# Rework of the PEER tail: split of the late expert values between TensorE and VectorE, the two final norms, and the pacing of early values and weight copies

A Trainium2 kernel in raw Bass, reviewed for correctness before it was run.

## The reference

~~~python
import jax, jax.numpy as jnp
from jax import lax
import numpy as np
D_MODEL = 2048
BATCH = 1
SEQ = 256
DEPTH = 1
MIX_WIDTH = D_MODEL
POOL_WIDTH = MIX_WIDTH // 2
POOL_WINDOWS = (2, 4, 8, 16)
POOL_GROUP = POOL_WIDTH // len(POOL_WINDOWS)
FOX_WIDTH = MIX_WIDTH - POOL_WIDTH
FOX_HEADS = 8
FOX_HEAD_DIM = FOX_WIDTH // FOX_HEADS
Q_BLOCK = 128
IN_COLS = POOL_WIDTH + 3 * FOX_WIDTH + FOX_HEADS
N_MEM = 256
XATTN_HEADS = 4
XATTN_HEAD_DIM = D_MODEL // XATTN_HEADS
PEER_HEADS = 8
PEER_KEYS = 128
PEER_EXPERTS = PEER_KEYS * PEER_KEYS
PEER_QUERY_DIM = 256
PEER_HALF = PEER_QUERY_DIM // 2
PEER_TOPK = 16
PEER_TOKEN_CHUNK = 128
EPS = 1e-6
kernel_name = "hymba_pool_fox_peer_layer"
def rms_norm(x, g):
    xf = x.astype(jnp.float32)
    y = xf * lax.rsqrt(jnp.mean(xf * xf, axis=-1, keepdims=True) + EPS)
    return (y * g.astype(jnp.float32)).astype(x.dtype)
def causal_window_mean(x, w):
    S = x.shape[1]
    cs = jnp.pad(jnp.cumsum(x.astype(jnp.float32), axis=1), ((0, 0), (1, 0), (0, 0)))
    upper = cs[:, 1:]
    lower = jnp.pad(cs, ((0, 0), (w - 1, 0), (0, 0)))[:, :S]
    count = jnp.minimum(jnp.arange(S) + 1, w).astype(jnp.float32)[None, :, None]
    return ((upper - lower) / count).astype(x.dtype)
def pool_mixer(a, pool_w, pool_scale):
    B, S, _ = a.shape
    groups = a.reshape(B, S, len(POOL_WINDOWS), POOL_GROUP)
    diffs = jnp.stack([causal_window_mean(groups[:, :, i], w) - groups[:, :, i]
                       for i, w in enumerate(POOL_WINDOWS)], axis=2)
    y = jnp.einsum('bsgc,gcd->bsgd', diffs, pool_w).reshape(B, S, POOL_WIDTH)
    return y * pool_scale
def forgetting_attention(q, k, v, f_logit):
    B, S, H, Dh = q.shape
    c = jnp.cumsum(jax.nn.log_sigmoid(f_logit.astype(jnp.float32)), axis=1).transpose(0, 2, 1)
    qh = q.transpose(0, 2, 1, 3) * (Dh ** -0.5)
    kh = k.transpose(0, 2, 1, 3)
    vh = v.transpose(0, 2, 1, 3)
    outs = []
    for start in range(0, S, Q_BLOCK):
        end = start + Q_BLOCK
        s = jnp.einsum('bhqd,bhkd->bhqk', qh[:, :, start:end], kh[:, :, :end]).astype(jnp.float32)
        s = s + c[:, :, start:end, None] - c[:, :, None, :end]
        causal = jnp.arange(end)[None, :] <= jnp.arange(start, end)[:, None]
        s = jnp.where(causal, s, -jnp.inf)
        p = jax.nn.softmax(s, axis=-1).astype(vh.dtype)
        outs.append(jnp.einsum('bhqk,bhkd->bhqd', p, vh[:, :, :end]))
    o = jnp.concatenate(outs, axis=2)
    return o.transpose(0, 2, 1, 3).reshape(B, S, H * Dh)
def memory_cross_attention(h, m, wq, wk, wv, wo):
    B, S, D = h.shape
    M = m.shape[1]
    q = (h @ wq).reshape(B, S, XATTN_HEADS, XATTN_HEAD_DIM)
    k = (m @ wk).reshape(B, M, XATTN_HEADS, XATTN_HEAD_DIM)
    v = (m @ wv).reshape(B, M, XATTN_HEADS, XATTN_HEAD_DIM)
    s = jnp.einsum('bshd,bmhd->bhsm', q, k).astype(jnp.float32) * (XATTN_HEAD_DIM ** -0.5)
    p = jax.nn.softmax(s, axis=-1).astype(v.dtype)
    o = jnp.einsum('bhsm,bmhd->bshd', p, v).reshape(B, S, D)
    return o @ wo
def peer_ffn(h, w_query, sub_keys, expert_u, expert_v):
    B, S, D = h.shape
    q = (h @ w_query).reshape(B, S, PEER_HEADS, 2, PEER_HALF)
    scores = jnp.einsum('bshcd,hckd->bshck', q, sub_keys).astype(jnp.float32)
    s_top, i_top = lax.top_k(scores, PEER_TOPK)
    cand = s_top[..., 0, :, None] + s_top[..., 1, None, :]
    cand_idx = i_top[..., 0, :, None] * PEER_KEYS + i_top[..., 1, None, :]
    cand = cand.reshape(B, S, PEER_HEADS, PEER_TOPK * PEER_TOPK)
    cand_idx = cand_idx.reshape(B, S, PEER_HEADS, PEER_TOPK * PEER_TOPK)
    best, pos = lax.top_k(cand, PEER_TOPK)
    expert_idx = jnp.take_along_axis(cand_idx, pos, axis=-1)
    gate = jax.nn.softmax(best, axis=-1).astype(h.dtype)
    T = B * S
    n_chunks = T // PEER_TOKEN_CHUNK
    K = PEER_HEADS * PEER_TOPK
    xs = h.reshape(n_chunks, PEER_TOKEN_CHUNK, D)
    idx = expert_idx.reshape(n_chunks, PEER_TOKEN_CHUNK, K)
    gs = gate.reshape(n_chunks, PEER_TOKEN_CHUNK, K)
    def chunk_fn(args):
        xc, ic, gc = args
        u = jnp.take(expert_u, ic, axis=0)
        act = jax.nn.gelu(jnp.einsum('ckd,cd->ck', u, xc), approximate=False)
        vv = jnp.take(expert_v, ic, axis=0)
        return jnp.einsum('ck,ckd->cd', gc * act, vv)
    out = lax.map(chunk_fn, (xs, idx, gs))
    return out.reshape(B, S, D)
def setup_inputs(seed: int = 0) -> dict:
    key = jax.random.key(seed)
    ks = jax.random.split(key, 24)
    n = jax.random.normal
    D = D_MODEL
    f32 = jnp.float32
    return {
        "x": n(ks[0], (BATCH, SEQ, D), f32),
        "mem": n(ks[1], (BATCH, N_MEM, D), f32),
        "mix_norm": 1.0 + 0.05 * n(ks[2], (DEPTH, D), f32),
        "w_in": n(ks[3], (DEPTH, D, IN_COLS), f32) * D ** -0.5,
        "b_forget": 3.0 + 0.1 * n(ks[4], (DEPTH, FOX_HEADS), f32),
        "pool_w": n(ks[5], (DEPTH, len(POOL_WINDOWS), POOL_GROUP, POOL_GROUP), f32) * POOL_GROUP ** -0.5,
        "pool_scale": 1.0 + 0.1 * n(ks[6], (DEPTH, POOL_WIDTH), f32),
        "w_out": n(ks[7], (DEPTH, MIX_WIDTH, D), f32) * MIX_WIDTH ** -0.5,
        "xattn_norm": 1.0 + 0.05 * n(ks[8], (DEPTH, D), f32),
        "mem_norm": 1.0 + 0.05 * n(ks[9], (DEPTH, D), f32),
        "xattn_wq": n(ks[10], (DEPTH, D, D), f32) * D ** -0.5,
        "xattn_wk": n(ks[11], (DEPTH, D, D), f32) * D ** -0.5,
        "xattn_wv": n(ks[12], (DEPTH, D, D), f32) * D ** -0.5,
        "xattn_wo": n(ks[13], (DEPTH, D, D), f32) * D ** -0.5,
        "peer_norm": 1.0 + 0.05 * n(ks[14], (DEPTH, D), f32),
        "peer_wq": n(ks[15], (DEPTH, D, PEER_HEADS * PEER_QUERY_DIM), f32) * D ** -0.5,
        "peer_sub_keys": n(ks[16], (DEPTH, PEER_HEADS, 2, PEER_KEYS, PEER_HALF), f32) * PEER_HALF ** -0.5,
        "peer_u": n(ks[17], (DEPTH, PEER_EXPERTS, D), f32) * D ** -0.5,
        "peer_v": n(ks[18], (DEPTH, PEER_EXPERTS, D), f32) * 0.3,
        "final_norm": 1.0 + 0.05 * n(ks[19], (D,), f32),
    }
def reference(x, mem, mix_norm, w_in, b_forget, pool_w, pool_scale, w_out,
              xattn_norm, mem_norm, xattn_wq, xattn_wk, xattn_wv, xattn_wo,
              peer_norm, peer_wq, peer_sub_keys, peer_u, peer_v, final_norm):
    B, S, _ = x.shape
    h = x
    for l in range(DEPTH):
        a = rms_norm(h, mix_norm[l])
        proj = a @ w_in[l]
        o0 = POOL_WIDTH
        a_pool = proj[..., :o0]
        q = proj[..., o0:o0 + FOX_WIDTH].reshape(B, S, FOX_HEADS, FOX_HEAD_DIM)
        k = proj[..., o0 + FOX_WIDTH:o0 + 2 * FOX_WIDTH].reshape(B, S, FOX_HEADS, FOX_HEAD_DIM)
        v = proj[..., o0 + 2 * FOX_WIDTH:o0 + 3 * FOX_WIDTH].reshape(B, S, FOX_HEADS, FOX_HEAD_DIM)
        f_logit = proj[..., o0 + 3 * FOX_WIDTH:] + b_forget[l]
        y_pool = pool_mixer(a_pool, pool_w[l], pool_scale[l])
        y_fox = forgetting_attention(q, k, v, f_logit)
        h = h + jnp.concatenate([y_pool, y_fox], axis=-1) @ w_out[l]
        m = rms_norm(mem, mem_norm[l])
        h = h + memory_cross_attention(rms_norm(h, xattn_norm[l]), m,
                                       xattn_wq[l], xattn_wk[l], xattn_wv[l], xattn_wo[l])
        h = h + peer_ffn(rms_norm(h, peer_norm[l]), peer_wq[l], peer_sub_keys[l], peer_u[l], peer_v[l])
    return rms_norm(h, final_norm)
_drawn_inputs = setup_inputs
def setup_inputs(seed=0):
    import zlib
    import numpy as np
    out = dict(_drawn_inputs(seed))
    spreads = {}
    factors = {'b_forget': 24.424, 'xattn_norm': 5.683, 'mem_norm': 4.429, 'peer_norm': 6.705}
    for name, (base, spread) in spreads.items():
        noise = np.random.default_rng([zlib.crc32(name.encode()), seed]).standard_normal(out[name].shape)
        drawn = base * np.exp(spread * noise) if base else spread * noise
        out[name] = __import__('jax').numpy.asarray(drawn.astype(out[name].dtype))
    for name, factor in factors.items():
        out[name] = (out[name] * factor).astype(out[name].dtype)
    return out
~~~

## The kernel before

This version passed the check below.

Parts that the change does not touch are left out, as marked.

~~~python
import concourse.bass as bass
from concourse import mybir
from contextlib import ExitStack
class Steps:
    def __init__(self, engine, semaphore, passed=None):
        self.engine, self.semaphore, self.passed, self.n = engine, semaphore, passed, 0
    def __call__(self, instruction, apart=False):
        instruction.then_inc(self.semaphore, 1)
        self.n, self.steps = self.n + 1, self.steps + 1
        self.engine.wait_ge(self.semaphore, self.n)
        if apart:
            self.engine.sem_inc(self.passed, 1)
    steps = 0
    def enter(self, i, per_turn):
        self.start, self.steps, self.per_turn = self.n, 0, per_turn
        self.n = i * per_turn + self.start
    def leave(self, turns):
        assert self.steps == self.per_turn, (self.steps, self.per_turn)
        self.n = self.start + turns * self.per_turn
def hybrid_layer(
    nc: bass.Bass, x, mem, mix_norm, w_in, b_forget, pool_w, pool_scale, w_out, xattn_norm, mem_norm,
    xattn_wq, xattn_wk, xattn_wv, xattn_wo, peer_norm, peer_wq, peer_sub_keys, peer_u, peer_v,
    final_norm, out,
):
    F32, F32R, BF16, U32 = mybir.dt.float32, mybir.dt.float32r, mybir.dt.bfloat16, mybir.dt.uint32
    ALU, ACT, AX = mybir.AluOpType, mybir.ActivationFunctionType, mybir.AxisListType
    P = 128
    S, D = x.shape[1], x.shape[2]
    TT = S // P
    KT = D // P
    PW = pool_scale.shape[1]
    FH = b_forget.shape[1]
    FD = (D - PW) // FH
    WINDOWS = (2, 4, 8, 16)
    GT = PW // len(WINDOWS) // P
    XH = 4
    XT = D // XH // P
    XSCALE, FSCALE = float(D // XH) ** -0.5, float(FD) ** -0.5
    PH = peer_sub_keys.shape[1]
    KEYS = peer_sub_keys.shape[3]
    TOP = 16
    EPS = 1e-6
    LOW, MASKED = -3.0e38, -1.0e30
    assert TT == 2 and FD == P and XT == 4 and KEYS == P and S == mem.shape[1]
    CW, KC = 512, 2
    CH = KT // KC
    RING = 4
    HALF = CH // 2
    CT = CW // P
    assert HALF == RING
    ITEMS = {}
# ... lines 52 to 55 left out
    LAST = at - 1
    T_IN = (PW + 2 * (D - PW)) // CW
    GROUPS = TT * PH
# ... lines 59 to 61 left out
    KB = 1024
# ... lines 63 to 77 left out
    SLOTS = 3 * RING
# ... lines 79 to 115 left out
    DENSE = 48
    WHOLE = 2
    FROM = KEYS - DENSE
    WB = 8
    BATCHES = P // WB
    HS = TOP * PH
# ... lines 122 to 124 left out
    VS = 4
# ... lines 126 to 138 left out
    NG = 4 * KT + PW // P
    gain_rows = put("gain_rows", [NG, P], F32)
    gains = put("gains", [P, NG], F32)
    G_MIX, G_MEM, G_X, G_PEER, G_POOL = 0, KT, 2 * KT, 3 * KT, 4 * KT
# ... lines 143 to 186 left out
    with ExitStack() as ctx:
        acc = ctx.enter_context(nc.psum_tensor("acc", [P, 2, 2, CW], F32))
        misc = ctx.enter_context(nc.psum_tensor("misc", [P, 4, CW], F32))
        def sem(name):
            return ctx.enter_context(nc.semaphore(name))
# ... lines 192 to 228 left out
        HW = CW // 2
        WKC = KC * CW // HW
        FIRST = ITEMS["peer"][0]
# ... lines 232 to 236 left out
        PAIRS = KT // 2
# ... lines 238 to 242 left out
        PC = CH * ITEMS["peer"][1]
        TILE0 = PH * TOP
        def v_slot(i):
            return v_parts[i // 2][:, i % 2, :]
        def u_index(n):
# ... lines 248 to 251 left out
        def u_before(n):
            return max((i for i in range(n) if u_index(i) == u_index(n)), default=None)
        def last_dot(slot):
            return max(n for n in range(GROUPS * TOP) if u_index(n) == slot)
        def scatters(p, k):
            if p < PH or k < 2:
                return range(0)
            if p < GROUPS - WHOLE:
                b = 3 * (p - PH) + (k - 8) // 3
                return range(b, b + 1) if k in (8, 11, 14) and b < BATCHES else range(0)
            b = BATCHES + 8 * (p - GROUPS + WHOLE)
            return range(b + (k - 2) * 8 // 14, b + (k - 1) * 8 // 14)
        def u_turn(n):
            return sum(u_index(i) == u_index(n) for i in range(n + 1))
        LATE = TILE0 - TOP
        def by_pe(m):
            return m >= LATE and m % 2 == 1
        def late_turn(m):
            return TILE0 + (m - LATE) // 2
        def added_before(m):
            return sum(not by_pe(i) for i in range(m))
        FIRST_V = 4
        def v_share(p):
            if p < 2:
                return range(0, FIRST_V * p)
            if p < PH:
                return range(FIRST_V + 6 * (p - 2), FIRST_V + 6 * (p - 1))
            at = FIRST_V + 6 * (PH - 2) + 11 * (p - PH)
            return range(at, min(at + 11, TILE0))
        def taken(p, k):
            n = len(v_share(p))
            return n if k >= TOP else sum(TOP * i + n < k * n for i in range(n))
        def late_slot(m):
            return (m + 4) % V2S
        def score_batch(b):
            return (b * HW, HW) if b < 2 else ((b - 1) * CW, CW)
        @block.sync
        def _(sp):
            def item(n, w, i, first=False, chunks=range(CH)):
                for j in chunks:
                    if not (first and j < RING):
                        sp.wait_ge((lo_even, lo_odd)[j % 2], n * HALF + (j // 2 - 1))
                    sp.dma_start(raw[:, j % RING, :, :],
                                 w[:, j * KC:(j + 1) * KC, bass.ts(i, CW)]).then_inc(raw_landed[j % RING], 16)
            for t in range(TT):
                sp.dma_start(h[:, t, :], x[0, t * P:(t + 1) * P, :]).then_inc(x_landed[t], 16)
            n0, _ = ITEMS["in"]
            item(n0, w_in_r, 0, first=True, chunks=range(1))
            for v, r in ((mix_norm, G_MIX), (mem_norm, G_MEM), (xattn_norm, G_X), (peer_norm, G_PEER), (pool_scale, G_POOL)):
                v2 = v.rearrange("o (k p) -> (o k) p", p=P)
# ... lines 302 to 342 left out
            for t in range(DENSE):
# ... lines 344 to 348 left out
                if t == 8:
                    sp.wait_ge(dot_done, GROUPS * TOP)
                    sp.dma_start(final_gain[:, :], final_norm.rearrange("(o d) -> o d", o=1).to_broadcast([P, D])).then_inc(fgain_landed, 16)
            for c in range(TT):
                for half in range(2):
                    sp.wait_ge((y_scaled, y_ready)[half], c + 1)
                    cols = slice(half * D // 2, (half + 1) * D // 2)
                    sp.dma_start(out[0, c * P:(c + 1) * P, cols], y_out[:, 1 - c, cols]).then_inc(out_landed, 16)
            sp.wait_ge(out_landed, 16 * 2 * TT)
        @block.gpsimd
        def _(pool):
# ... lines 360 to 402 left out
            def gather_v(n, slot, landed):
                last = FROM * KEYS - 1 if n // TOP < GROUPS - WHOLE else KEYS * KEYS - 1
                nc.gpsimd.indirect_dma_start(
                    out=v_slot(slot), out_offset=None, in_=v_rows,
                    in_offset=bass.IndirectOffsetOnAxis(ap=idx[:, n // TOP, n % TOP:n % TOP + 1], axis=0),
                    bounds_check=last, oob_is_err=False).then_inc(landed, 16)
            pool.wait_ge(routed, 1)
            pool.wait_ge(chunk_used, ITEMS["peer"][0] * CH)
            for k in range(TOP):
                gather_u(0, k)
            def first_values(n):
                if n >= VS:
                    pool.wait_ge(v_used, n - VS + 1)
                elif n == 2:
                    pool.wait_ge(peer_used, PC - CH)
# ... lines 418 to 430 left out
            for m in range(TILE0):
                slot = late_slot(m)
                if m >= V2S and by_pe(m - V2S):
                    pool.wait_ge(v_used, late_turn(m - V2S) + 1)
                elif m >= V2S:
                    pool.wait_ge(v_added, added_before(m - V2S + 1))
                elif slot < VS:
                    pool.wait_ge(v_used, TILE0 - VS + slot + 1)
                else:
                    pool.wait_ge(dot_done, GROUPS * TOP)
                gather_v(TILE0 + m, slot, late_landed[slot])
        @block.scalar
        def _(act):
            def high_parts(n, half, first=False, chunks=None):
                for j in chunks or range(half * HALF, half * HALF + HALF):
                    act.wait_ge(raw_landed[j % RING], n * (2 * 16) + 16 * (j // RING + 1))
                    if not first:
                        act.wait_ge(chunk_used, n * CH + (j - RING + 1))
                    nc.scalar.activation(w_hi[:, j % RING, :, :], raw[:, j % RING, :, :], ACT.Copy).then_inc(hi_done, 1)
            def square_sums(src, i, before, fresh=False):
                for t in range(TT):
                    if not fresh:
                        act.wait_ge(squares, before * TT + (t - 1))
                    nc.scalar.activation(junk[:, t, :], src(t), ACT.Square, accum_out=sq[:, t, bass.ds(i, 1)]).then_inc(squares, 1)
            def root(k):
                act.wait_ge(var_ready, k)
# ... lines 457 to 467 left out
            act.wait_ge(x_landed[1], 16)
            nc.scalar.activation(normed[:, 1, D // 2:], h[:, 1, D // 2:], ACT.Square, accum_out=sq[:, 1, 1:2]).then_inc(x_squared, 1)
            act.wait_ge(table_ready, 1)
            root(1)
# ... lines 472 to 539 left out
            for f in range(FH):
                if f == FH // 2:
                    high_parts(n0 + 1, 1)
                for t in range(TT):
                    part = foxs[:, f, t * P:(2 * t + 1) * P]
                    nc.scalar.activation(part, part, ACT.Exp, bias=fneg[:, f, t:t + 1], scale=FSCALE,
                                         accum_out=fsum[:, f, t:t + 1]).then_inc(fexp_done, 1)
            high_parts(n0 + 2, 0)
            high_parts(n0 + 2, 1)
# ... lines 549 to 575 left out
            def x_exps(i):
                q = i % 2
                for t in range(TT):
                    act.wait_ge(xneg_ready, i * TT + t + 1)
                    nc.scalar.activation(xp[:, i, t, :], misc[:, 2 * q + t, 0:S], ACT.Exp, bias=xneg[:, q, t:t + 1],
                                         scale=xfac[:, t:t + 1], accum_out=xsum[:, q, t:t + 1]).then_inc(xexp_done, 1)
            residual_items("out", t2_hi, G_X, PAIR0["h1"], 4)
            n0, items = ITEMS["q"]
# ... lines 584 to 600 left out
            def gate_exp(g):
                act.wait_ge(nbest_ready, g + 1)
                nc.scalar.activation(exps[:, :], best[:, :], ACT.Exp, bias=neg_best[:, 0:1],
                                     accum_out=exp_sum[:, 0:1]).then_inc(gexp_done, 1)
            def diagonals(ns):
                for n in ns:
                    act.wait_ge(wts_ready, n // TOP + 1)
                    if n >= 4:
                        act.wait_ge(v_used, n - 3)
                    nc.scalar.activation(diag[:, n % 4, :], ident[:, :], ACT.Copy,
                                         scale=low_wts[:, n // TOP, n % TOP:n % TOP + 1]).then_inc(diag_ready, 1)
            def late_diagonal(m):
                n = late_turn(m)
                act.wait_ge(v_used, n - 3)
                nc.scalar.activation(diag[:, n % 4, :], ident[:, :], ACT.Copy,
                                     scale=low_wts[:, PH + m // TOP, m % TOP:m % TOP + 1]).then_inc(diag_ready, 1)
            def weights_T(b):
                c, t = b // BATCHES, b % BATCHES * WB
                act.wait_ge(wT_done, b + 1)
                nc.scalar.activation(wT[c][:, :, t:t + WB], acc[:, 0, b % 2, 0:WB * DENSE].rearrange("p (t x) -> p x t", x=DENSE),
                                     ACT.Copy).then_inc(wT_copied, 1)
            def key_one_hots(b):
                t, q, rows = b % BATCHES * WB, b % 2, HS if b < BATCHES else HS - WHOLE * TOP
                act.wait_ge(lists_copied, b // BATCHES + 1)
                if b >= 2:
                    act.wait_ge(wT_done, b - 1)
# ... lines 627 to 631 left out
                nc.scalar.activation(hotA[0:rows, q, :, :], hotA[0:rows, q, :, :], ACT.Relu, scale=-2.0, bias=1.0).then_inc(key_hot, 1)
            def gelu(g, q, c):
                act.wait_ge(dots_summed, g + 1)
                nc.scalar.activation(acts[:, q, :], dot_sums[:, q, :], ACT.Gelu, scale=rstd[:, c:c + 1]).then_inc(gelu_done, 1)
            def period(p):
                share = v_share(p)
                for k in range(TOP):
                    diagonals(share[taken(p, k):taken(p, k + 1)])
                    if k == 2 and p in (PH, GROUPS - WHOLE):
                        key_one_hots(0 if p == PH else BATCHES)
                    if k == 5 and p + 1 < GROUPS:
                        gate_exp(p + 1)
                    for b in scatters(p, k):
                        if (b + 1) % BATCHES:
                            key_one_hots(b + 1)
                        weights_T(b)
                gelu(p, p % 2, p // PH)
            def finish(c):
                for i in range(4):
                    act.wait_ge(y_added, 4 * c + i + 1)
                    if c or i >= 2:
                        act.wait_ge(y_squared, 4 * c + i - 1)
                    nc.scalar.activation(junk[:, i % 2, :], y_sum[:, c, i * CW:(i + 1) * CW], ACT.Square,
                                         accum_out=sq[:, c, i:i + 1]).then_inc(y_squared, 1)
                act.wait_ge(y_var, c + 1)
                nc.scalar.activation(rt[:, c:c + 1], ss[:, c:c + 1], ACT.Sqrt).then_inc(y_root, 1)
                act.wait_ge(y_rstd, c + 1)
                nc.scalar.activation(y_out[:, 1 - c, 0:D // 2], y_out[:, 1 - c, 0:D // 2], ACT.Copy, scale=rstd[:, c:c + 1]).then_inc(y_scaled, 1)
            def evacuate_queries(i):
                act.wait_ge(peer_used, i * CH + CH)
                if i >= 2:
                    act.wait_ge(ps_done, TT * i)
                if i == 0:
                    nc.scalar.activation(pq[:, 0, CT // 2:, :], acc[:, 1, 0, :].rearrange("p (c s) -> p c s", s=S), ACT.Copy).then_inc(acc_free, 1)
                    return
                nc.scalar.activation(pq[:, i % 2, :, :], acc[:, (i + 1) % 2, :, :].rearrange("p b (c s) -> p (b c) s", s=S),
                                     ACT.Copy).then_inc(acc_free, 1)
            def peer_scores(b):
                at, width = score_batch(b)
# ... lines 671 to 675 left out
            act.wait_ge(peer_used, HALF)
            nc.scalar.activation(pq[:, 0, 0:2, P:S], acc[:, 0, 1, 0:2 * P].rearrange("p (c s) -> p c s", s=P), ACT.Copy).then_inc(head_read, 1)
            act.wait_ge(rstd_ready, 4)
            act.wait_ge(ps_done, 2)
            at, width = score_batch(0)
            nc.scalar.activation(scores[:, 1, at:at + width], misc[:, 1, 0:width], ACT.Copy, scale=rstd[:, 1:2]).then_inc(second_scores, 1)
            gate_exp(0)
            evacuate_queries(0)
            peer_scores(1)
            evacuate_queries(1)
            peer_scores(2)
            gate_exp(1)
            evacuate_queries(2)
            peer_scores(3)
            gelu(0, 0, 0)
            gate_exp(2)
            evacuate_queries(items - 1)
            peer_scores(items)
            diagonals(v_share(1))
            gelu(1, 1, 0)
            for p in range(2, GROUPS):
                period(p)
            nc.scalar.activation(warm[:, :], zeros[:, 0:1], ACT.Sqrt).then_inc(table_ready, 1)
            act.wait_ge(wts_ready, GROUPS)
            for m in range(LATE + 1, TILE0, 2):
                if m == LATE + 5:
                    finish(0)
                late_diagonal(m)
            finish(1)
        @block.vector
        def _(dve):
            step = Steps(dve, dve_step, passed=passed)
            def low_parts(n, half, chunks=None):
                for j in chunks or range(half * HALF + 1, half * HALF + HALF, 2):
                    dve.wait_ge(hi_done, n * CH + (j + 1))
                    nc.vector.tensor_tensor(w_lo[:, j % RING, :, :], raw[:, j % RING, :, :],
                                            w_hi[:, j % RING, :, :].bitcast(F32), ALU.subtract).then_inc(lo_odd, 1)
            def reciprocal_root(k, sums):
                if sums is not None:
                    dve.wait_ge(squares, sums)
                    step(nc.vector.tensor_reduce(ss[:, :], sq[:, :, :], AX.X, ALU.add))
                nc.vector.tensor_scalar(ss[:, :], ss[:, :], 1.0 / D, EPS, ALU.mult, ALU.add).then_inc(var_ready, 1)
                dve.wait_ge(root_ready, k)
                nc.vector.reciprocal(rstd[:, :], rt[:, :]).then_inc(rstd_ready, 1)
# ... lines 720 to 728 left out
            def evacuate(n, q, dst):
                dve.wait_ge(chunk_used, n * CH + CH)
                nc.vector.tensor_copy(dst, acc[:, q, :, :]).then_inc(acc_free, 1)
            def transposed(q):
                return acc[:, q, :, :].rearrange("p b (c s) -> p (b c) s", s=S)
# ... lines 734 to 747 left out
            for half in range(2):
                cols = slice(half * D // 2, (half + 1) * D // 2)
                nc.vector.tensor_scalar(normed[:, 0, cols], h[:, 0, cols], rstd[:, 0:1], None, ALU.mult).then_inc(normed_ready[0], 1)
            dve.wait_ge(gains_T, 1)
            nc.vector.tensor_copy(gains[:, :], misc[:, 3, 0:NG]).then_inc(gains_ready, 1)
# ... lines 753 to 779 left out
            step(nc.vector.tensor_scalar(fz[:, :], misc[0:FH, 0, 0:S], bf[:, 0:1], None, ALU.add))
            nc.vector.scalar_tensor_tensor(fa[:, :], fz[:, :], -1.0, fz[:, :], ALU.mult, ALU.max).then_inc(fa_ready, 1)
            dve.wait_ge(fa_ready, 1)
            step(nc.vector.tensor_scalar(fz[:, :], fz[:, :], 0.0, None, ALU.min))
# ... lines 784 to 821 left out
            def score_max(u):
                f, t = u // TT, u % TT
                dve.wait_ge(qk_done, u + 1)
                nc.vector.tensor_tensor_reduce(
                    out=foxs[:, f, t * P:(2 * t + 1) * P], in0=misc[:, u % 2, 0:(t + 1) * P], in1=mask[:, (1 - t) * P:2 * P],
                    scale=1.0, scalar=LOW, op0=ALU.add, op1=ALU.max, accum_out=fmax[:, f, t:t + 1]).then_inc(qk_read, 1)
            def mem_lo(p):
                pair_lo(tr_hi, PAIRS + p + 1, mem_bank(p), t2_hi, t2_lo, 2 * p, G_MEM)
# ... lines 830 to 838 left out
            low_parts(T_IN + 1, 0, chunks=(3,))
            nc.vector.tensor_scalar(normed[:, 0, :], normed[:, 0, :], rstd[:, 0:1], None, ALU.mult).then_inc(normed_ready[0], 1)
            for j in range(CH):
                score_max(CH + j)
# ... lines 843 to 848 left out
            dve.wait_ge(qk_read, FH * TT)
            nc.vector.tensor_scalar(fneg[:, :, :], fmax[:, :, :], -FSCALE, None, ALU.mult).then_inc(fneg_ready, 1)
            mem_lo(3)
            evacuate(T_IN + 1, 1, foxv[:, :, CW:2 * CW])
# ... lines 853 to 906 left out
            def residual_items(name, hi, lo, gain, pair0):
                n0, items = ITEMS[name]
                for i in range(items):
# ... lines 910 to 919 left out
                    nc.vector.tensor_tensor(hs[:, i % 2, :, :], acc[:, i % 2, :, :], h[:, :, i * CW:(i + 1) * CW],
                                            ALU.add).then_inc(acc_free, 1)
                    if n0 + i + 1 < FIRST:
                        low_parts(n0 + i + 1, 0, chunks=(3,))
# ... lines 924 to 928 left out
            def x_max(i):
                q = i % 2
                for t in range(TT):
                    dve.wait_ge(xs_done, i * TT + t + 1)
                    step(nc.vector.tensor_reduce(xmax[:, q, t:t + 1], misc[:, 2 * q + t, 0:S], AX.X, ALU.max))
                    nc.vector.tensor_scalar(xneg[:, q, t:t + 1], xmax[:, q, t:t + 1], xfac[:, t:t + 1], -1.0,
                                            ALU.mult, ALU.mult).then_inc(xneg_ready, 1)
            def x_norm(i):
                q = i % 2
                for t in range(TT):
                    dve.wait_ge(xexp_done, i * TT + t + 1)
                    step(nc.vector.reciprocal(xrec[:, q, t:t + 1], xsum[:, q, t:t + 1]))
                    nc.vector.tensor_scalar(xp[:, i, t, :], xp[:, i, t, :], xrec[:, q, t:t + 1], None,
                                            ALU.mult).then_inc(xp_ready, 1)
            residual_items("out", t2_hi, t2_lo, G_X, PAIR0["h1"])
            n0, items = ITEMS["q"]
# ... lines 945 to 976 left out
            dve.wait_ge(head_done, 1)
            nc.vector.tensor_copy(pq[:, 0, 0:2, 0:P], acc[:, 0, 0, 0:2 * P].rearrange("p (c s) -> p c s", s=P)).then_inc(head_read, 1)
            at, width = score_batch(0)
            dve.wait_ge(ps_done, 1)
            nc.vector.tensor_scalar(scores[:, 0, at:at + width], misc[:, 0, 0:width], rstd[:, 0:1], None, ALU.mult).then_inc(first_scores, 1)
            dve.wait_ge(first_scores, 1)
            def top16(rows):
# ... lines 984 to 1002 left out
            def route_experts(g):
                c = g // PH
                nc.vector.tensor_scalar(neg_best[:, :], best[:, 0:1], -1.0, None, ALU.mult).then_inc(nbest_ready, 1)
                nc.vector.tensor_scalar(ab[:, 0, :], pos[:, :], 4, None, ALU.logical_shift_right)
                step(nc.vector.tensor_scalar(ab[:, 1, :], pos[:, :], TOP - 1, None, ALU.bitwise_and))
# ... lines 1008 to 1014 left out
                nc.vector.scalar_tensor_tensor(idx[:, g, :], lists[:, 0, c, at], float(KEYS), lists[:, 1, c, at],
                                               ALU.mult, ALU.add).then_inc(routed, 1)
            def gates(g):
                dve.wait_ge(gexp_done, g + 1)
                step(nc.vector.reciprocal(exp_rec[:, :], exp_sum[:, :]))
                step(nc.vector.tensor_scalar(gate[:, g % 4, :], exps[:, :], exp_rec[:, 0:1], None, ALU.mult))
            def sum_dots(g, q):
                dve.wait_ge(dot_done, g * TOP + TOP)
                nc.vector.tensor_tensor(dot_sums[:, q, :], dots[:, q, 0, :], dots[:, q, 1, :], ALU.add).then_inc(dots_summed, 1)
            def weights(g):
                c, at = g // PH, slice(g % PH * TOP, (g % PH + 1) * TOP)
                dve.wait_ge(gelu_done, g + 1)
                step(nc.vector.tensor_tensor(lists[:, 2, c, at], acts[:, g % 2, :], gate[:, g % 4, :], ALU.mult))
                nc.vector.scalar_tensor_tensor(low_wts[:, g, :], lists[:, 0, c, at], float(FROM if g < GROUPS - WHOLE else KEYS), lists[:, 2, c, at],
                                               ALU.is_lt, ALU.mult).then_inc(wts_ready, 1)
            def take_lists(c):
                dve.wait_ge(lists_done, c + 1)
                rows = HS if c == 0 else HS - WHOLE * TOP
                if c:
                    dve.wait_ge(key_hot, BATCHES)
                    dve.wait_ge(hot_ready, BATCHES)
                nc.vector.tensor_copy(listsT[0:rows, :, :].rearrange("p a t -> p (a t)"), acc[0:rows, 1, 0, 0:3 * P]).then_inc(lists_copied, 1)
            def one_hots(b):
                t, q, rows = b % BATCHES * WB, b % 2, HS if b < BATCHES else HS - WHOLE * TOP
                if b >= 2:
                    dve.wait_ge(wT_done, b - 1)
                dve.wait_ge(lists_copied, b // BATCHES + 1)
                step(nc.vector.tensor_tensor(hotB[0:rows, q, :, :], listsT[0:rows, 0, t:t + WB].unsqueeze(2).to_broadcast([rows, WB, DENSE]),
                                             keys[0:rows, FROM:].unsqueeze(1).to_broadcast([rows, WB, DENSE]), ALU.is_equal))
                nc.vector.tensor_tensor(hotB[0:rows, q, :, :], hotB[0:rows, q, :, :],
                                        listsT[0:rows, 2, t:t + WB].unsqueeze(2).to_broadcast([rows, WB, DENSE]),
                                        ALU.mult).then_inc(hot_ready, 1)
            def dot_products(g, q, c, ks, first=False):
                for k in ks:
                    n = g * TOP + k
# ... lines 1050 to 1054 left out
                    nc.vector.tensor_tensor_reduce(out=product[:, D // 2:], in0=u_slot(n)[:, D // 2:], in1=hn[:, c, D // 2:], scale=1.0, scalar=0.0,
                                                   op0=ALU.mult, op1=ALU.add, accum_out=dots[:, q, 1, k:k + 1]).then_inc(dot_done, 1)
            def period(g):
                q, c, more = g % 2, g // PH, g + 1 < GROUPS
# ... lines 1059 to 1066 left out
                for k in range(2, TOP):
                    for b in scatters(g, k):
                        one_hots(b)
                    dot_products(g, q, c, range(k, k + 1))
                    if k == 3 and more:
                        route_pairs(g + 1)
                    if k == 5 and more:
                        route_experts(g + 1)
                    if k == 9 and more:
                        gates(g + 1)
                sum_dots(g, q)
            def add_values(m):
                dve.wait_ge(late_landed[late_slot(m)], 16 * (m // V2S + 1))
                if m:
                    dve.wait_ge(v_added, added_before(m))
                nc.vector.scalar_tensor_tensor(y_sum[:, 1, :], v_slot(late_slot(m)), low_wts[:, PH + m // TOP, m % TOP:m % TOP + 1],
                                               (y_sum if m else h)[:, 1, :], ALU.mult, ALU.add).then_inc(v_added, 1)
            def finish(c):
                dve.wait_ge(y_done, c + 1)
                for i in range(4):
                    cols = slice(i * CW, (i + 1) * CW)
                    if c == 0:
                        ins = nc.vector.tensor_tensor(y_sum[:, c, cols], misc[:, i, :], h[:, c, cols], ALU.add)
                    else:
                        ins = nc.vector.tensor_tensor(y_sum[:, c, cols], acc[:, i // 2, i % 2, :], y_sum[:, c, cols], ALU.add)
                    ins.then_inc(y_added, 1)
                dve.wait_ge(fgain_landed, 16)
                dve.wait_ge(y_added, 4 * c + 4)
                step(nc.vector.tensor_tensor(y_out[:, 1 - c, 0:D // 2], y_sum[:, c, 0:D // 2], final_gain[:, 0:D // 2], ALU.mult))
                dve.wait_ge(y_squared, 4 * (c + 1))
                step(nc.vector.tensor_reduce(ss[:, c:c + 1], sq[:, c, :], AX.X, ALU.add))
                nc.vector.tensor_scalar(ss[:, c:c + 1], ss[:, c:c + 1], 1.0 / D, EPS, ALU.mult, ALU.add).then_inc(y_var, 1)
                dve.wait_ge(y_root, c + 1)
                nc.vector.reciprocal(rstd[:, c:c + 1], rt[:, c:c + 1]).then_inc(y_rstd, 1)
                dve.wait_ge(y_rstd, c + 1)
                nc.vector.scalar_tensor_tensor(y_out[:, 1 - c, D // 2:D], y_sum[:, c, D // 2:D], rstd[:, c:c + 1], final_gain[:, D // 2:D],
                                               ALU.mult, ALU.mult).then_inc(y_ready, 1)
            def route(g):
                route_keys(g)
                route_pairs(g)
                route_experts(g)
            route(0)
            dot_products(0, 0, 0, range(0, 4), first=True)
            gates(0)
# ... lines 1111 to 1120 left out
            route_keys(2)
            dot_products(1, 1, 0, range(9, 11))
            route_pairs(2)
            dot_products(1, 1, 0, range(11, 13))
            route_experts(2)
            dot_products(1, 1, 0, range(13, 15))
            gates(2)
            dot_products(1, 1, 0, range(15, TOP))
            sum_dots(1, 1)
            for g in range(2, GROUPS):
                period(g)
            for m in range(TILE0):
                if m == 3:
                    weights(GROUPS - 1)
                if m == LATE:
                    finish(0)
                if not by_pe(m):
                    add_values(m)
            dve.wait_ge(v_added, added_before(TILE0))
            finish(1)
        @block.tensor
        def _(pe):
            def chunk_ready(n, j):
                pe.wait_ge((lo_even, lo_odd)[j % 2], n * HALF + (j // 2 + 1))
            def products(n, q, hi, lo, turned, between={}, ready=None):
                pe.wait_ge(acc_free, n + 1)
                for j in range(CH):
                    if ready is not None:
                        pe.wait_ge(ready[0], ready[1] + j + 1)
                    chunk_ready(n, j)
                    s = j % RING
                    for kk in range(KC):
                        kt = j * KC + kk
                        first, last = kt == 0, kt == KT - 1
                        if turned:
# ... lines 1156 to 1179 left out
            pe.wait_ge(small_landed, 16 * 5)
            nc.tensor.transpose(misc[:, 3, 0:NG], gain_rows[:, :], ident[0:NG, 0:NG]).then_inc(gains_T, 1)
            pe.wait_ge(normed_ready[0], 1)
            pe.wait_ge(normed_ready[1], 1)
            pe.wait_ge(gains_ready, 1)
            def normed_pair(p, wait0=None):
# ... lines 1186 to 1188 left out
                transposes(p, p % 4, lambda t, kk: normed[:, t, (2 * p + kk) * P:(2 * p + kk + 1) * P],
                           None if wait0 is None else tr_lo, (wait0 or 0) + p)
            for p in range(4):
                normed_pair(p)
# ... lines 1193 to 1206 left out
            def fox_scores(u):
# ... lines 1208 to 1216 left out
                nc.tensor.matmul(o, sel_r[:, f, :], cum_hi[:, 0:keys], start=False, stop=False)
                nc.tensor.matmul(o, sel_r[:, f, :], cum_lo[:, 0:keys], start=False, stop=True).then_inc(qk_done, 1)
            def pool_products(g):
                pe.wait_ge(diff_ready, len(WINDOWS))
# ... lines 1221 to 1253 left out
            def fox_values(j):
# ... lines 1255 to 1262 left out
                if j:
# ... lines 1264 to 1268 left out
                    nc.tensor.matmul(misc[:, 2 + e % 2, P:S], foxv[:, 1, e * P:(e + 1) * P], pT[:, e % 2, 2 * P:3 * P],
                                     start=False, stop=True).then_inc(fo_done, 1)
            assert items == 4 and FH == CH
            products(n0 + 2, 0, t2_hi, t2_lo, True)
# ... lines 1273 to 1344 left out
            def p_scores(b, ts=range(TT)):
# ... lines 1346 to 1355 left out
                for t in ts:
# ... lines 1357 to 1362 left out
                    ins.then_inc(ps_done, 1)
            def head_chunks(bank, half, j, cols):
                u, width = half * HALF + j, cols.stop - cols.start
                for kk in range(WKC):
# ... lines 1367 to 1413 left out
            query_item(3, HALF - 1)
            p_scores(4)
            pe.wait_ge(scores_ready, items)
            low = [misc[:, n, :] for n in range(4)]
            high = [acc[:, n // 2, n % 2, :] for n in range(4)]
            def take_values(n):
                pe.wait_ge(v_landed[n % VS], 16 * (n // VS + 1))
                pe.wait_ge(diag_ready, n + 1)
                for i, o in enumerate(low):
                    ins = nc.tensor.matmul(o, diag[:, n % 4, :], v_slot(n % VS)[:, i * CW:(i + 1) * CW], start=False, stop=False)
                ins.then_inc(v_used, 1)
            def take_late(m):
                n = late_turn(m)
                pe.wait_ge(late_landed[late_slot(m)], 16 * (m // V2S + 1))
                pe.wait_ge(diag_ready, n + 1)
                for i, o in enumerate(high):
                    ins = nc.tensor.matmul(o, diag[:, n % 4, :], v_slot(late_slot(m))[:, i * CW:(i + 1) * CW], start=False, stop=m == TILE0 - 1)
                return ins
            def turn_lists(c):
                pe.wait_ge(wts_ready, PH if c == 0 else GROUPS - WHOLE)
                if c:
                    pe.wait_ge(wT_copied, BATCHES)
                rows = HS if c == 0 else HS - WHOLE * TOP
                for a in range(3):
                    ins = nc.tensor.transpose(acc[0:rows, 1, 0, a * P:(a + 1) * P], lists[:, a, c, 0:rows], ident[:, :])
                ins.then_inc(lists_done, 1)
            def scatter_weights(b):
                rows = HS if b < BATCHES else HS - WHOLE * TOP
                pe.wait_ge(hot_ready, b + 1)
                pe.wait_ge(key_hot, b + 1)
                if b >= 2:
                    pe.wait_ge(wT_copied, b - 1)
# ... lines 1446 to 1457 left out
            for p in range(2, GROUPS):
# ... lines 1459 to 1462 left out
                    turn_lists(1)
                for k in range(TOP):
                    for n in share[taken(p, k):taken(p, k + 1)]:
                        take_values(n)
                    for b in scatters(p, k):
                        scatter_weights(b)
            pe.wait_ge(wT_copied, 2 * BATCHES)
            for t in range(DENSE):
                pe.wait_ge(tile_landed[t % 3], 16 * (t // 3 + 1))
                ins = dense_tile(t, 0)
                if t < DENSE - 3:
                    dense_tile(t, 1).then_inc(tile_used, 1)
            ins.then_inc(y_done, 1)
            for t in range(DENSE - 3, DENSE):
                dense_tile(t, 1)
            for m in range(LATE + 1, TILE0 - 1, 2):
                take_late(m).then_inc(v_used, 1)
            take_late(TILE0 - 1).then_inc(y_done, 1)
_INS = ['x', 'mem', 'mix_norm', 'w_in', 'b_forget', 'pool_w', 'pool_scale', 'w_out', 'xattn_norm', 'mem_norm', 'xattn_wq',
        'xattn_wk', 'xattn_wv', 'xattn_wo', 'peer_norm', 'peer_wq', 'peer_sub_keys', 'peer_u', 'peer_v', 'final_norm']
_OUTS = [((1, 256, 2048), 'float32')]
def kernel(**inputs):
    import numpy as _np
    import concourse.bacc as _bacc
    from concourse import mybir as _mybir
    from concourse.bass_utils import run_bass_kernel_spmd as _run
    nc = _bacc.Bacc("TRN2", target_bir_lowering=False, num_devices=1)
    arrays, args = {}, []
    for name in _INS:
        a = _np.ascontiguousarray(inputs[name])
        arrays[f"in_{name}_dram"] = a
        args.append(nc.dram_tensor(f"in_{name}_dram", a.shape, _mybir.dt.from_np(a.dtype), kind="ExternalInput").ap())
    for i, (shape, dtype) in enumerate(_OUTS):
        dt = _mybir.dt.from_np(_np.dtype(dtype))
        args.append(nc.dram_tensor(f"out_{i}_dram", shape, dt, kind="ExternalOutput").ap())
# ... lines 1498 to 1501 left out
~~~

## The change

The change shortens the end of the layer. The last three expert values of the second token tile are shared: TensorE accumulates their first 512 columns in PSUM and VectorE adds the other 1536. VectorE's running sum for the first 512 columns enters PSUM through an identity matmul, so the final squares and gain can read that bank directly. The first tile's norm is cut into pieces interleaved with late additions, early values are paced 12 and 8 per period, and ScalarE copies each weight batch one scatter later so that it does not wait on TensorE.

~~~diff
--- before.py
+++ after.py
@@ -263,27 +263,32 @@
             return range(b + (k - 2) * 8 // 14, b + (k - 1) * 8 // 14)
         def u_turn(n):
             return sum(u_index(i) == u_index(n) for i in range(n + 1))
         LATE = TILE0 - TOP
+        SHARED = TILE0 - 3
+        BY_PE = (SHARED - 1 - LATE) // 2
         def by_pe(m):
-            return m >= LATE and m % 2 == 1
+            return LATE < m < SHARED - 1 and m % 2 == 1
         def late_turn(m):
-            return TILE0 + (m - LATE) // 2
+            return TILE0 + (m - LATE) // 2 if m < SHARED else TILE0 + BY_PE + m - SHARED
         def added_before(m):
             return sum(not by_pe(i) for i in range(m))
         FIRST_V = 4
         def v_share(p):
             if p < 2:
                 return range(0, FIRST_V * p)
             if p < PH:
                 return range(FIRST_V + 6 * (p - 2), FIRST_V + 6 * (p - 1))
-            at = FIRST_V + 6 * (PH - 2) + 11 * (p - PH)
-            return range(at, min(at + 11, TILE0))
+            if p < GROUPS - WHOLE:
+                return range(FIRST_V + 36 + 12 * (p - PH), FIRST_V + 48 + 12 * (p - PH))
+            return range(TILE0 - 8 * (GROUPS - p), TILE0 - 8 * (GROUPS - p - 1))
         def taken(p, k):
             n = len(v_share(p))
             return n if k >= TOP else sum(TOP * i + n < k * n for i in range(n))
         def late_slot(m):
             return (m + 4) % V2S
+        def high_bank(i):
+            return acc[:, i // 2, i % 2, :]
         def score_batch(b):
             return (b * HW, HW) if b < 2 else ((b - 1) * CW, CW)
         @block.sync
         def _(sp):
@@ -643,17 +648,29 @@
                         gate_exp(p + 1)
                     for b in scatters(p, k):
                         if (b + 1) % BATCHES:
                             key_one_hots(b + 1)
-                        weights_T(b)
+                        if b % BATCHES:
+                            weights_T(b - 1)
+                if p in (GROUPS - WHOLE - 1, GROUPS - 1):
+                    weights_T(BATCHES - 1 if p < GROUPS - 1 else 2 * BATCHES - 1)
                 gelu(p, p % 2, p // PH)
-            def finish(c):
+            def squares_0():
                 for i in range(4):
-                    act.wait_ge(y_added, 4 * c + i + 1)
-                    if c or i >= 2:
-                        act.wait_ge(y_squared, 4 * c + i - 1)
-                    nc.scalar.activation(junk[:, i % 2, :], y_sum[:, c, i * CW:(i + 1) * CW], ACT.Square,
-                                         accum_out=sq[:, c, i:i + 1]).then_inc(y_squared, 1)
+                    act.wait_ge(y_added, i + 1)
+                    if i >= 2:
+                        act.wait_ge(y_squared, i - 1)
+                    nc.scalar.activation(junk[:, i % 2, :], y_sum[:, 0, i * CW:(i + 1) * CW], ACT.Square,
+                                         accum_out=sq[:, 0, i:i + 1]).then_inc(y_squared, 1)
+            def squares_1():
+                act.wait_ge(y_done, 2)
+                for i in range(4):
+                    act.wait_ge(y_squared, 4 + i - 1)
+                    if i:
+                        act.wait_ge(y_added, 4 + i)
+                    nc.scalar.activation(junk[:, i % 2, :], y_sum[:, 1, i * CW:(i + 1) * CW] if i else high_bank(0), ACT.Square,
+                                         accum_out=sq[:, 1, i:i + 1]).then_inc(y_squared, 1)
+            def scaled(c):
                 act.wait_ge(y_var, c + 1)
                 nc.scalar.activation(rt[:, c:c + 1], ss[:, c:c + 1], ACT.Sqrt).then_inc(y_root, 1)
                 act.wait_ge(y_rstd, c + 1)
                 nc.scalar.activation(y_out[:, 1 - c, 0:D // 2], y_out[:, 1 - c, 0:D // 2], ACT.Copy, scale=rstd[:, c:c + 1]).then_inc(y_scaled, 1)
@@ -696,13 +713,18 @@
             for p in range(2, GROUPS):
                 period(p)
             nc.scalar.activation(warm[:, :], zeros[:, 0:1], ACT.Sqrt).then_inc(table_ready, 1)
             act.wait_ge(wts_ready, GROUPS)
-            for m in range(LATE + 1, TILE0, 2):
-                if m == LATE + 5:
-                    finish(0)
+            for m in range(LATE + 1, LATE + 6, 2):
                 late_diagonal(m)
-            finish(1)
+            squares_0()
+            scaled(0)
+            for m in range(LATE + 7, SHARED - 1, 2):
+                late_diagonal(m)
+            for m in range(SHARED, TILE0):
+                late_diagonal(m)
+            squares_1()
+            scaled(1)
         @block.vector
         def _(dve):
             step = Steps(dve, dve_step, passed=passed)
             def low_parts(n, half, chunks=None):
@@ -1078,22 +1100,38 @@
             def add_values(m):
                 dve.wait_ge(late_landed[late_slot(m)], 16 * (m // V2S + 1))
                 if m:
                     dve.wait_ge(v_added, added_before(m))
-                nc.vector.scalar_tensor_tensor(y_sum[:, 1, :], v_slot(late_slot(m)), low_wts[:, PH + m // TOP, m % TOP:m % TOP + 1],
-                                               (y_sum if m else h)[:, 1, :], ALU.mult, ALU.add).then_inc(v_added, 1)
-            def finish(c):
-                dve.wait_ge(y_done, c + 1)
+                at = 0 if m < SHARED else CW
+                nc.vector.scalar_tensor_tensor(y_sum[:, 1, at:], v_slot(late_slot(m))[:, at:], low_wts[:, PH + m // TOP, m % TOP:m % TOP + 1],
+                                               (y_sum if m else h)[:, 1, at:], ALU.mult, ALU.add).then_inc(v_added, 1)
+            def take_sums():
+                dve.wait_ge(v_used, TILE0 + BY_PE)
+                dve.wait_ge(v_added, added_before(SHARED))
+                step(nc.vector.tensor_tensor(y_sum[:, 1, CW:], acc[:, :, :, :].rearrange("p a b c -> p (a b c)")[:, CW:], y_sum[:, 1, CW:], ALU.add))
+            def add_last():
+                m = TILE0 - 1
+                dve.wait_ge(late_landed[late_slot(m)], 16 * (m // V2S + 1))
+                dve.wait_ge(v_added, added_before(m))
+                for i in range(1, 4):
+                    cols = slice(i * CW, (i + 1) * CW)
+                    nc.vector.scalar_tensor_tensor(y_sum[:, 1, cols], v_slot(late_slot(m))[:, cols], low_wts[:, PH + m // TOP, m % TOP:m % TOP + 1],
+                                                   y_sum[:, 1, cols], ALU.mult, ALU.add).then_inc(y_added, 1)
+            def first_sums():
+                dve.wait_ge(y_done, 1)
                 for i in range(4):
                     cols = slice(i * CW, (i + 1) * CW)
-                    if c == 0:
-                        ins = nc.vector.tensor_tensor(y_sum[:, c, cols], misc[:, i, :], h[:, c, cols], ALU.add)
-                    else:
-                        ins = nc.vector.tensor_tensor(y_sum[:, c, cols], acc[:, i // 2, i % 2, :], y_sum[:, c, cols], ALU.add)
-                    ins.then_inc(y_added, 1)
+                    nc.vector.tensor_tensor(y_sum[:, 0, cols], misc[:, i, :], h[:, 0, cols], ALU.add).then_inc(y_added, 1)
+            def gained(c):
                 dve.wait_ge(fgain_landed, 16)
-                dve.wait_ge(y_added, 4 * c + 4)
-                step(nc.vector.tensor_tensor(y_out[:, 1 - c, 0:D // 2], y_sum[:, c, 0:D // 2], final_gain[:, 0:D // 2], ALU.mult))
+                dve.wait_ge(y_added, 4 if c == 0 else 5)
+                if c:
+                    nc.vector.tensor_tensor(y_out[:, 0, CW:D // 2], y_sum[:, 1, CW:D // 2], final_gain[:, CW:D // 2], ALU.mult)
+                    dve.wait_ge(y_squared, 5)
+                    step(nc.vector.tensor_tensor(y_out[:, 0, 0:CW], high_bank(0), final_gain[:, 0:CW], ALU.mult))
+                else:
+                    step(nc.vector.tensor_tensor(y_out[:, 1, 0:D // 2], y_sum[:, 0, 0:D // 2], final_gain[:, 0:D // 2], ALU.mult))
+            def scaled(c):
                 dve.wait_ge(y_squared, 4 * (c + 1))
                 step(nc.vector.tensor_reduce(ss[:, c:c + 1], sq[:, c, :], AX.X, ALU.add))
                 nc.vector.tensor_scalar(ss[:, c:c + 1], ss[:, c:c + 1], 1.0 / D, EPS, ALU.mult, ALU.add).then_inc(y_var, 1)
                 dve.wait_ge(y_root, c + 1)
@@ -1132,13 +1170,22 @@
             for m in range(TILE0):
                 if m == 3:
                     weights(GROUPS - 1)
                 if m == LATE:
-                    finish(0)
-                if not by_pe(m):
+                    first_sums()
+                if m == LATE + 3:
+                    gained(0)
+                if m == LATE + 5:
+                    scaled(0)
+                if m == SHARED:
+                    take_sums()
+                if m == TILE0 - 1:
+                    add_last()
+                elif not by_pe(m):
                     add_values(m)
-            dve.wait_ge(v_added, added_before(TILE0))
-            finish(1)
+            gained(1)
+            dve.wait_ge(y_added, 7)
+            scaled(1)
         @block.tensor
         def _(pe):
             def chunk_ready(n, j):
                 pe.wait_ge((lo_even, lo_odd)[j % 2], n * HALF + (j // 2 + 1))
@@ -1425,10 +1472,11 @@
             def take_late(m):
                 n = late_turn(m)
                 pe.wait_ge(late_landed[late_slot(m)], 16 * (m // V2S + 1))
                 pe.wait_ge(diag_ready, n + 1)
-                for i, o in enumerate(high):
-                    ins = nc.tensor.matmul(o, diag[:, n % 4, :], v_slot(late_slot(m))[:, i * CW:(i + 1) * CW], start=False, stop=m == TILE0 - 1)
+                for i, o in enumerate(high if m < SHARED else high[:1]):
+                    ins = nc.tensor.matmul(o, diag[:, n % 4, :], v_slot(late_slot(m))[:, i * CW:(i + 1) * CW], start=False,
+                                           stop=m in (SHARED - 2, TILE0 - 1) and (i > 0 or m >= SHARED))
                 return ins
             def turn_lists(c):
                 pe.wait_ge(wts_ready, PH if c == 0 else GROUPS - WHOLE)
                 if c:
@@ -1474,9 +1522,13 @@
                     dense_tile(t, 1).then_inc(tile_used, 1)
             ins.then_inc(y_done, 1)
             for t in range(DENSE - 3, DENSE):
                 dense_tile(t, 1)
-            for m in range(LATE + 1, TILE0 - 1, 2):
+            for m in range(LATE + 1, SHARED - 1, 2):
+                take_late(m).then_inc(v_used, 1)
+            pe.wait_ge(v_added, added_before(SHARED))
+            nc.tensor.matmul(high[0], ident[:, :], y_sum[:, 1, 0:CW], start=False, stop=False)
+            for m in range(SHARED, TILE0 - 1):
                 take_late(m).then_inc(v_used, 1)
             take_late(TILE0 - 1).then_inc(y_done, 1)
 _INS = ['x', 'mem', 'mix_norm', 'w_in', 'b_forget', 'pool_w', 'pool_scale', 'w_out', 'xattn_norm', 'mem_norm', 'xattn_wq',
         'xattn_wk', 'xattn_wv', 'xattn_wo', 'peer_norm', 'peer_wq', 'peer_sub_keys', 'peer_u', 'peer_v', 'final_norm']
~~~

## The check

The check is the build for the chip, then a run in the instruction-level simulator with its race detector on. The run must end, and the outputs must be finite and agree with the reference within bounds. The ways it can end:

A. it passes
B. a data race: two accesses to the same memory (SBUF, PSUM or DRAM) that nothing orders, a PSUM bank conflict among them
C. a semaphore race: a wait that different increments can meet, or an increment or clear that is not ordered with a wait and can change what the wait sees
D. deadlock or hang: instructions wait on each other for ever, whether the build finds the cycle, the simulator stops, or the run times out
E. NaN or inf turns up in an output or on the way
F. wrong values: finite, but they differ from the reference by more than the check allows
G. a read of memory that was never written or still holds another tile's data, or an access out of bounds
H. the build refuses the kernel: no space, an operand or instruction that the hardware rules do not allow, or a check of the builder such as low-precision accumulation
I. the chip stops the program with an error

## The review, before the run

Constants: `TILE0`=128, `LATE`=112, `SHARED`=125, `BY_PE`=6. `by_pe` holds for 113, 115, …, 123. `late_turn` gives those 128..133 and gives 125..127 the turns 134..136, with no gap or repeat.

**diag ring.** ScalarE emits 113, 115, 117, then `squares_0` and `scaled(0)`, then 119, 121, 123, 125, 126, 127. That is turn order. `act.wait_ge(v_used, n - 3)` frees slot `n % 4`. Turn 136 needs `v_used` 133, which is `take_late(121)`. TensorE waits for `diag_ready` n+1 in the same order.

**v_added.** VectorE increments it for every m below 127 that is not by_pe, 121 in all. `added_before(SHARED)` is 119 and `added_before(127)` is 121, so both waits are reachable and exact.

**v_used.** 128 + 6 = 134 when `take_late(123)` ends, which is what `take_sums` awaits. The two later increments come from 125 and 126.

**PSUM acc.** `take_sums` reads columns `CW:`, banks 1 to 3, after `v_used` 134. From then on TensorE writes only `high[:1]`, bank 0. Bank 0 is read by ScalarE after `y_done` 2, then by VectorE after `y_squared` 5, so those reads are also apart. Stop flags: banks 1–3 at m=123, bank 0 at m=127. Multi-bank reads of `acc` already occur in `evacuate`.

**Identity matmul.** It waits for `v_added` 119, so `y_sum[:, 1, 0:CW]` holds h plus all VectorE terms through m=124. Later VectorE writes start at `CW`, so nothing overwrites the operand. `ident` is still live, since `late_diagonal` reads it, and it already transposes fp32 rows. Nothing is counted twice: bank 0 holds dense, by-PE, running sum and 125..127. Columns `CW:` get `take_sums`, then 125 and 126, then `add_last`.

**y_added / y_squared.** `y_added` is 4 + 3 = 7. `squares_1` waits for 5, 6, 7, and `scaled(1)` follows a wait for 7. `y_squared` ends at 8. The `junk` halves are protected by waits 3, 4, 5, 6. `gained(1)` writes columns 512..1023 without an increment, but a later stepped VectorE instruction and `y_rstd` cover it. `ab[:, 0, :]` in the passing version uses the same form.

**Gather slots.** m−V2S never reaches the shared values, so their slots are not reused. By-PE predecessors are released through `late_turn(m - V2S) + 1`.

**v_share.** 0–4, then six per period to 40, then 12 per period for p=8..13 to 112, then 112–120 and 120–128. This covers 0..127 in order. The weights needed are at most group 6 in p=13, long ready.

**Delayed `weights_T`.** At scatter b ScalarE does `key_one_hots(b + 1)` (needs `wT_done` b), then `weights_T(b - 1)` (also needs b). `scatter_weights(b)` needs `wT_copied` b−1, supplied at step b−1. Batch 15 is copied at the end of p=13, before `gelu(13)`, so `turn_lists(1)` gets its 16. Batch 31 is copied at the end of p=15, before the dense wait for 32.

**Cycles at the tail.** VectorE's `scaled(0)` at m=117 needs `squares_0`, which needs `v_used` only up to 127, from values taken before the dense tiles. TensorE's wait for 119 precedes nothing that VectorE needs to get there. VectorE's wait for 134 precedes nothing that TensorE's turns through 133 need.

**Numerics.** Only the summation order changes. An fp32 identity product should preserve the sum well within bounds.

**Least trust.** `gained(1)` writes `y_out[:, 0, CW:D // 2]` before `y_done` 2, while TensorE may still read columns 0:CW of the last late slots. The layout of `y_out` is not shown. Even if it coincided with a late slot, those columns differ from the ones still being read, and dense and by-PE reads are finished by `v_used` 134. Only an offset overlap would race. The unseen Pool loop that paces early gathers is the second doubt, but the order of values is unchanged.

Chances: A 86, B 5, C 1, D 3, E 1, F 2, G 1, H 1, I 0.

Forecast: A

## The result

The version passed the check. It also gave the right result on a Trainium2 chip.

## An earlier try

An earlier version of this change failed with a data race:

~~~text
PsumBankConflict: PSUM bank conflict (core 0): Activation READ(acc) and the earlier DVE READ(acc) both use PSUM bank 0, partitions 0-31, and nothing orders them: the earlier instruction is DVE instruction #2056 and engine Activation is only synchronized with DVE instructions through #2049. Two engines may not access one 2048-byte PSUM bank within the same 32-partition quadrant at the same time, reads included and whether or not their bytes overlap (here partitions 0-127 on DVE and 0-127 on Activation): the bank is one single-ported RAM per partition and the hardware does not arbitrate. On trn2 the NEFF runs to completion and NRT reports TRAINIUM_NC_ERROR_TYPE_PSUM_COLLISION (NRT_EXEC_COMPLETED_WITH_ERR, code 1004), a colliding read can return corrupted data and a colliding Activation or DVE write is mostly dropped; measured for every pairing of a PE write, an Activation read or write and a DVE read or write in one block, clean across quadrants and across banks. Order the two with a semaphore wait, or put them on different banks. (neuron-cc's scheduler fences such pairs, in a pass concourse does not run; Tile serializes the accesses to each PSUM bank.)
[cut]
~~~

From that version to this one:

~~~diff
--- before.py
+++ after.py
@@ -1119,21 +1119,21 @@
             def first_sums():
                 dve.wait_ge(y_done, 1)
                 for i in range(4):
                     cols = slice(i * CW, (i + 1) * CW)
                     nc.vector.tensor_tensor(y_sum[:, 0, cols], misc[:, i, :], h[:, 0, cols], ALU.add).then_inc(y_added, 1)
             def gained(c):
                 dve.wait_ge(fgain_landed, 16)
                 dve.wait_ge(y_added, 4 if c == 0 else 5)
                 if c:
-                    dve.wait_ge(y_done, 2)
-                    nc.vector.tensor_tensor(y_out[:, 0, 0:CW], high_bank(0), final_gain[:, 0:CW], ALU.mult)
-                    step(nc.vector.tensor_tensor(y_out[:, 0, CW:D // 2], y_sum[:, 1, CW:D // 2], final_gain[:, CW:D // 2], ALU.mult))
+                    nc.vector.tensor_tensor(y_out[:, 0, CW:D // 2], y_sum[:, 1, CW:D // 2], final_gain[:, CW:D // 2], ALU.mult)
+                    dve.wait_ge(y_squared, 5)
+                    step(nc.vector.tensor_tensor(y_out[:, 0, 0:CW], high_bank(0), final_gain[:, 0:CW], ALU.mult))
                 else:
                     step(nc.vector.tensor_tensor(y_out[:, 1, 0:D // 2], y_sum[:, 0, 0:D // 2], final_gain[:, 0:D // 2], ALU.mult))
             def scaled(c):
                 dve.wait_ge(y_squared, 4 * (c + 1))
                 step(nc.vector.tensor_reduce(ss[:, c:c + 1], sq[:, c, :], AX.X, ALU.add))
                 nc.vector.tensor_scalar(ss[:, c:c + 1], ss[:, c:c + 1], 1.0 / D, EPS, ALU.mult, ALU.add).then_inc(y_var, 1)
                 dve.wait_ge(y_root, c + 1)
                 nc.vector.reciprocal(rstd[:, c:c + 1], rt[:, c:c + 1]).then_inc(y_rstd, 1)
                 dve.wait_ge(y_rstd, c + 1)
~~~

## Why

The riskiest place is PSUM bank 0 of `acc` at the end, and the earlier try decides it. There, both engines waited for the same event. `squares_1` on ScalarE waited for `y_done` 2 and read `high_bank(0)`, and `gained(1)` on VectorE ran `dve.wait_ge(y_done, 2)` and read the same bank. TensorE's write preceded both reads, but nothing ordered one read against the other. The tool refused it: "nothing orders them … reads included".

This version replaces that wait with `dve.wait_ge(y_squared, 5)`. `squares_0` makes four increments of `y_squared`, and the fifth is on `squares_1`'s first Square, the only one there that reads PSUM. VectorE's read therefore follows ScalarE's, which itself followed `y_done` 2, so the dependency on the last matmul is kept through ScalarE. The multiply of columns 512 to 1023 reads only SBUF, and `fgain_landed` 16 and `y_added` 5 cover its inputs, so it goes ahead of the wait. With a wait for 4, `squares_0` alone would meet it, and neither the last matmul nor ScalarE's read would be ordered (not run).

TensorE and VectorE may also use `acc` at the same time. `take_sums` waits for `v_used` 134: 128 early values plus six late turns, for the odd values 113 to 123. From then on TensorE writes only `high[:1]`, which is bank 0, while `take_sums` reads columns `CW:`, which are banks 1 to 3, because 512 fp32 fill one 2 KiB bank. Had `take_late` for 125 or later written all four banks, nothing would have ordered it against that read (not run).

Two engines hold parts of one sum. The identity matmul waits for `added_before(SHARED)`, 125 − 6 = 119, so `y_sum[:, 1, 0:CW]` already includes m=124. Later additions start at column `CW`, so the operand is not overwritten. Each of 125, 126 and 127 adds columns 0 to 511 on TensorE and the rest on VectorE, once each.

`take_sums` does not increment `v_added`. The wait for 119 ahead of m=125 would not cover its in-place write; `step(...)` does. The Trainium skill, page "VectorE: DVE Perf Modes", states that the pipeline drain does not make a read-after-write on this engine safe. A plain instruction there would have left that dependency open (not run).

The delayed copies need a flush. At scatter b ScalarE issues `weights_T(b - 1)`, and `if b % BATCHES` skips b=16. Batch 15 is copied at the end of period 13. In code order on ScalarE, that flush stands before `key_one_hots(16)` in period 14, which waits for `lists_copied` 2. Those lists come from `take_lists(1)`, after `turn_lists(1)`, which waits for `wT_copied` 16. Without the flush the count would stop at 15 and the three engines would wait on each other (not run).

In the `diag` ring, turn 136 reuses slot 0 after `v_used` 133, which means turn 132, m=121, is done.

The evidence does not settle where `y_out` lies or how large `V2S` is. The pass shows that the detector found no unordered access there and that the values agreed, not the addresses. It also does not show whether the change is faster.

## On a chip

The result states that this version also gave the right result on a Trainium2 chip, so the pass is not left standing alone. The Trainium skill, page "PSUM — Partial Sum Buffer", says that colliding readers can return wrong data near the edge of the overlap window even with no error raised. A clean status alone would therefore not clear bank 0. A correct chip run speaks for the timing it met, while the ordering wait in the code does not depend on timing; the number and timing of chip runs are not shown.

## The review in hindsight

The forecast was right. The deciding step is the sentence "Bank 0 is read by ScalarE after `y_done` 2, then by VectorE after `y_squared` 5, so those reads are also apart." It treats two reads of one bank as a hazard and finds the wait that separates them, the very wait that the earlier try lacked.

That step was right but brief. It got one sentence, with no count showing that the fifth increment of `y_squared` belongs to the PSUM read. The least trust went to where `y_out` lies in SBUF, which the printed code does not settle. With two engines reading `high_bank(0)` after one producer, the count is worth writing out.

The flush was placed correctly for batches 15 and 31. The review did not spell out the wait cycle that a missing flush would close.

## What to carry to other kernels

When a change lets two engines read one PSUM bank directly on the same partitions, order the two reads against each other as well as against the write. A shared wait on the producer releases both at once, and the earlier try shows that two unordered reads of one bank within one quadrant count as a conflict. Chain the second reader on the first reader's completion, and count the increments to show that the awaited value cannot be reached before that read completes. SBUF work can go ahead of the wait, as here, but check what orders its own operands and destination.
